# A change to a kernel

A Trainium2 kernel in Tile. Each change is traced through the code before it is run; then its result is given, and at the end why.

## The reference

~~~python
import jax, jax.numpy as jnp
from jax import lax
import numpy as np
D_MODEL = 1024
BATCH = 1
SEQ = 1024
DEPTH = 1
N_SB_HEADS = 8
SB_HEAD_DIM = 64
SB_WIDTH = N_SB_HEADS * SB_HEAD_DIM
POOL_WINDOWS = (2, 4, 8, 16)
N_POOL_GROUPS = len(POOL_WINDOWS)
POOL_GROUP_DIM = 128
POOL_WIDTH = N_POOL_GROUPS * POOL_GROUP_DIM
MIX_WIDTH = SB_WIDTH + POOL_WIDTH
IN_PROJ_WIDTH = 3 * SB_WIDTH + POOL_WIDTH
Q_BLOCK = 128
N_EXPERT_GROUPS = 4
EXPERTS_PER_GROUP = 4
N_EXPERTS = N_EXPERT_GROUPS * EXPERTS_PER_GROUP
TOP_K_IN_GROUP = 2
EXPERT_HIDDEN = 512
DEEPNORM_ALPHA = (2.0 * DEPTH) ** 0.25
DEEPNORM_BETA = (8.0 * DEPTH) ** -0.25
LN_EPS = 1e-5
N_MOD = 6
kernel_name = "hybrid_stickbreak_pool_hmoe_deepnorm_adaln"
def layer_norm(x, gain=None, bias=None):
    xf = x.astype(jnp.float32)
    mu = jnp.mean(xf, axis=-1, keepdims=True)
    var = jnp.mean(jnp.square(xf - mu), axis=-1, keepdims=True)
    y = (xf - mu) * lax.rsqrt(var + LN_EPS)
    if gain is not None:
        y = y * gain.astype(jnp.float32) + bias.astype(jnp.float32)
    return y.astype(x.dtype)
def stick_breaking_attention(q, k, v):
    seq = q.shape[2]
    scale = SB_HEAD_DIM ** -0.5
    outs = []
    for blk in range(seq // Q_BLOCK):
        start = blk * Q_BLOCK
        end = start + Q_BLOCK
        qb = q[:, :, start:end]
        kb = k[:, :, :end]
        vb = v[:, :, :end]
        z = jnp.einsum('bhqd,bhkd->bhqk', qb, kb).astype(jnp.float32) * scale
        q_pos = start + jnp.arange(Q_BLOCK)[:, None]
        k_pos = jnp.arange(end)[None, :]
        causal = k_pos < q_pos
        log_beta = jnp.where(causal, jax.nn.log_sigmoid(z), -jnp.inf)
        log_not_beta = jnp.where(causal, jax.nn.log_sigmoid(-z), 0.0)
        after = lax.cumsum(log_not_beta, axis=3, reverse=True) - log_not_beta
        att = jnp.exp(log_beta + after)
        outs.append(jnp.einsum('bhqk,bhkd->bhqd', att.astype(vb.dtype), vb))
    return jnp.concatenate(outs, axis=2)
def causal_pool_minus_self(xg, window):
    seq = xg.shape[1]
    xf = xg.astype(jnp.float32)
    cs = jnp.cumsum(xf, axis=1)
    lag = jnp.pad(cs, ((0, 0), (window, 0), (0, 0)))[:, :seq]
    count = jnp.minimum(jnp.arange(seq) + 1, window).astype(jnp.float32)
    mean = (cs - lag) / count[None, :, None]
    return (mean - xf).astype(xg.dtype)
def multiscale_pool(p, w_pool, pool_scale):
    b, s, _ = p.shape
    groups = [causal_pool_minus_self(p[..., g * POOL_GROUP_DIM:(g + 1) * POOL_GROUP_DIM], w)
              for g, w in enumerate(POOL_WINDOWS)]
    pooled = jnp.stack(groups, axis=2)
    mixed = jnp.einsum('bsgc,gce->bsge', pooled, w_pool).reshape(b, s, POOL_WIDTH)
    return mixed * pool_scale
def hierarchical_moe(u, w_rg, b_rg, w_re, b_re, w_gate, w_up, w_down):
    t, d = u.shape
    g_logits = (u @ w_rg).astype(jnp.float32) + b_rg.astype(jnp.float32)
    g_prob = jax.nn.softmax(g_logits, axis=-1)
    g_p, g_idx = lax.top_k(g_prob, 1)
    e_logits = ((u @ w_re).astype(jnp.float32) + b_re.astype(jnp.float32)).reshape(
        t, N_EXPERT_GROUPS, EXPERTS_PER_GROUP)
    e_sel = jnp.take_along_axis(e_logits, g_idx[:, :, None], axis=1)[:, 0]
    e_top, e_idx = lax.top_k(e_sel, TOP_K_IN_GROUP)
    e_w = jax.nn.softmax(e_top, axis=-1) * g_p
    expert_id = g_idx * EXPERTS_PER_GROUP + e_idx
    combine = jnp.sum(jax.nn.one_hot(expert_id, N_EXPERTS, dtype=jnp.float32) * e_w[..., None],
                      axis=1)
    y = jnp.zeros((t, d), jnp.float32)
    for e in range(N_EXPERTS):
        h = jax.nn.silu(u @ w_gate[e]) * (u @ w_up[e])
        y = y + combine[:, e:e + 1] * (h @ w_down[e]).astype(jnp.float32)
    return y.astype(u.dtype)
def setup_inputs(seed: int = 0) -> dict:
    key = jax.random.key(seed)
    ks = jax.random.split(key, 20)
    f32 = jnp.float32
    n = lambda k, shape, s: jax.random.normal(k, shape, f32) * s
    d = D_MODEL
    w_in = n(ks[4], (DEPTH, d, IN_PROJ_WIDTH), d ** -0.5)
    v_cols = jnp.zeros((IN_PROJ_WIDTH,), f32).at[2 * SB_WIDTH:3 * SB_WIDTH].set(1.0)
    w_in = w_in * (1.0 + (DEEPNORM_BETA - 1.0) * v_cols)
    return {
        "x": n(ks[0], (BATCH, SEQ, d), 1.0),
        "c": n(ks[1], (BATCH, d), 1.0),
        "w_ada": n(ks[2], (DEPTH, d, N_MOD * d), 0.1 * d ** -0.5),
        "b_ada": n(ks[3], (DEPTH, N_MOD * d), 0.01),
        "w_in": w_in,
        "w_pool": n(ks[5], (DEPTH, N_POOL_GROUPS, POOL_GROUP_DIM, POOL_GROUP_DIM), POOL_GROUP_DIM ** -0.5),
        "pool_scale": 1.0 + n(ks[6], (DEPTH, POOL_WIDTH), 0.05),
        "w_out": n(ks[7], (DEPTH, MIX_WIDTH, d), DEEPNORM_BETA * MIX_WIDTH ** -0.5),
        "ln1_g": 1.0 + n(ks[8], (DEPTH, d), 0.02),
        "ln1_b": n(ks[9], (DEPTH, d), 0.02),
        "w_router_group": n(ks[10], (DEPTH, d, N_EXPERT_GROUPS), d ** -0.5),
        "b_router_group": n(ks[11], (DEPTH, N_EXPERT_GROUPS), 0.01),
        "w_router_expert": n(ks[12], (DEPTH, d, N_EXPERTS), d ** -0.5),
        "b_router_expert": n(ks[13], (DEPTH, N_EXPERTS), 0.01),
        "w_gate": n(ks[14], (DEPTH, N_EXPERTS, d, EXPERT_HIDDEN), d ** -0.5),
        "w_up": n(ks[15], (DEPTH, N_EXPERTS, d, EXPERT_HIDDEN), DEEPNORM_BETA * d ** -0.5),
        "w_down": n(ks[16], (DEPTH, N_EXPERTS, EXPERT_HIDDEN, d), DEEPNORM_BETA * EXPERT_HIDDEN ** -0.5),
        "ln2_g": 1.0 + n(ks[17], (DEPTH, d), 0.02),
        "ln2_b": n(ks[18], (DEPTH, d), 0.02),
    }
def reference(x, c, w_ada, b_ada, w_in, w_pool, pool_scale, w_out, ln1_g, ln1_b,
              w_router_group, b_router_group, w_router_expert, b_router_expert,
              w_gate, w_up, w_down, ln2_g, ln2_b):
    b, s, d = x.shape
    heads = lambda t: t.reshape(b, s, N_SB_HEADS, SB_HEAD_DIM).transpose(0, 2, 1, 3)
    for layer in range(DEPTH):
        mod = jax.nn.silu(c) @ w_ada[layer] + b_ada[layer]
        shift1, scale1, gate1, shift2, scale2, gate2 = [m[:, None, :] for m in jnp.split(mod, N_MOD, axis=-1)]
        u = layer_norm(x) * (1.0 + scale1) + shift1
        proj = u @ w_in[layer]
        q, k, v, p = jnp.split(proj, [SB_WIDTH, 2 * SB_WIDTH, 3 * SB_WIDTH], axis=-1)
        o_sb = stick_breaking_attention(heads(q), heads(k), heads(v))
        o_sb = o_sb.transpose(0, 2, 1, 3).reshape(b, s, SB_WIDTH)
        o_pool = multiscale_pool(p, w_pool[layer], pool_scale[layer])
        mixed = jnp.concatenate([o_sb, o_pool], axis=-1) @ w_out[layer]
        x = layer_norm(DEEPNORM_ALPHA * x + (1.0 + gate1) * mixed, ln1_g[layer], ln1_b[layer])
        u = layer_norm(x) * (1.0 + scale2) + shift2
        y = hierarchical_moe(u.reshape(b * s, d), w_router_group[layer], b_router_group[layer],
                             w_router_expert[layer], b_router_expert[layer],
                             w_gate[layer], w_up[layer], w_down[layer]).reshape(b, s, d)
        x = layer_norm(DEEPNORM_ALPHA * x + (1.0 + gate2) * y, ln2_g[layer], ln2_b[layer])
    return x
_drawn_inputs = setup_inputs
def setup_inputs(seed=0):
    import zlib
    import numpy as np
    out = dict(_drawn_inputs(seed))
    spreads = {}
    factors = {'b_ada': 6.167,
     'pool_scale': 3.402,
     'ln1_g': 24.574,
     'ln1_b': 23.372,
     'b_router_group': 200.0,
     'b_router_expert': 200.0,
     'ln2_g': 23.757,
     'ln2_b': 23.998,
     'w_router_expert': 19.226,
     'w_router_group': 6.523,
     'w_gate': 5.814,
     'w_up': 5.431,
     'w_down': 5.434}
    for name, (base, spread) in spreads.items():
        noise = np.random.default_rng([zlib.crc32(name.encode()), seed]).standard_normal(out[name].shape)
        drawn = base * np.exp(spread * noise) if base else spread * noise
        out[name] = __import__('jax').numpy.asarray(drawn.astype(out[name].dtype))
    for name, factor in factors.items():
        out[name] = (out[name] * factor).astype(out[name].dtype)
    return out
~~~

## The kernel

This version passes the check below. Parts that the changes do not touch are left out, as marked.

~~~python
from contextlib import ExitStack
import numpy as np
import concourse.bass as bass
import concourse.tile as tile
from concourse import mybir
from concourse._compat import with_exitstack
F32 = mybir.dt.float32
F32R = mybir.dt.float32r
BF16 = mybir.dt.bfloat16
I32 = mybir.dt.int32
AF = mybir.ActivationFunctionType
OP = mybir.AluOpType
PSUM = bass.MemoryType.PSUM
DRAM = bass.MemoryType.DRAM
P = 128
S = 1024
D = 1024
NT = S // P
KC = D // P
HD = 64
HB = 64
PICK = (mybir.EngineType.Pool, lambda nc: nc.gpsimd)
HALF = (slice(0, HD), slice(HD, P))
TG = 2
NPAIR = 4
# ... lines 26 to 34 left out
L2 = 1
L4 = 2
NB = 2
PY = 1
PT = 0.0
NFILL = 47
NSB = NFILL - 2
# ... lines 42 to 47 left out
PRE = 0
# ... lines 49 to 55 left out
LS = 800
BS1 = 14
BR1 = 2
BS2 = 16
BR2 = 2
BATCH = ((1, 0), (3, 2), (5, 4), (6, 6), (7, 7))
ADA = (0, 2, 4, 6, 8, 11, 14, 17, 20)
# ... lines 63 to 74 stand in the diff
FL = 2
UP = tuple(range(8))
DN = tuple(range(7, -1, -1))
ORDERS = (UP, UP, DN, DN)
WINDOWS = (2, 4, 8, 16)
def row_bcast(ap, n, off=0):
    return bass.AP(tensor=ap.tensor, offset=ap.offset + off, ap=[[0, P], [1, n]])
@with_exitstack
def hybrid_layer(ctx: ExitStack, tc: tile.TileContext, x, c, w_ada, b_ada, w_qk, w_v, w_p, w_pool,
                 pool_scale, w_out, ln1_g, ln1_b, w_r, b_r, w_moe, ln2_g, ln2_b, eye, out):
    nc = tc.nc
    consts = ctx.enter_context(tc.tile_pool(name="consts", bufs=1))
    dram = ctx.enter_context(tc.tile_pool(name="dram", bufs=1, space=DRAM))
    pss = ExitStack()
    ps = pss.enter_context(tc.tile_pool(name="ps", bufs=2, space=PSUM))
    ybuf = dram.tile([S, D], F32, name="ybuf")
    u2d = dram.tile([S, D], F32, name="u2d")
# ... lines 92 to 96 left out
    ident = consts.tile([P, P], F32, name="ident")
    nc.sync.dma_start(ident, eye)
    tri = consts.tile([P, P], BF16, name="tri")
    nc.vector.tensor_scalar(tri, diff, 0.0, None, op0=OP.is_gt)
    mlim = consts.tile([P, P], F32, name="mlim")
    nc.vector.tensor_scalar(mlim, tri, -0.5, 3.0e38, op0=OP.add, op1=OP.mult)
    zcol = consts.tile([P, 1], F32, name="zcol")
    nc.gpsimd.memset(zcol, 0.0)
# ... lines 105 to 117 left out
    def after(a, b, c=mybir.DependencyClass.NoSync):
        tc.add_manual_dep(b.ins, a.ins.name, mybir.DependencyInfo(c, mybir.DependencyReason.DATA), reason="order")
    def layer_norm_stats(src, st):
# ... lines 121 to 126 left out
        nc.vector.tensor_scalar(rs, mv[:, 1:2], EPS, None, op0=OP.add)
        nc.gpsimd.tensor_tensor(rs, rs, nhalf, op=OP.pow)
        return mv[:, 0:1], rs
    low, attn, ph = ExitStack(), ExitStack(), ExitStack()
    hold = ctx.enter_context(tc.tile_pool(name="hold", bufs=1))
    arena = hold.tile([P, 4, D], F32, name="arena")
    mixT = hold.tile([P, KC, S], F32, name="mixT")
    if True:
        up = ph.enter_context(tc.tile_pool(name="up", side="right", bufs=1))
        uh = up.tile([P, KC, S], F32R, name="uh")
        ul = up.tile([P, KC, S], F32R, name="ul")
        wi = ph.enter_context(tc.tile_pool(name="wi", side="right", bufs=2))
        sgl = [None]
        def load_w(src, raw=None, m="av"):
            raw_first = raw is not None
            if raw is None:
# ... lines 143 to 145 left out
            if m[0] == "a":
                ih = nc.scalar.activation(h, raw, AF.Copy)
                if raw_first and SGA:
                    after(sgl[0], ih)
            elif m[0] == "v":
                nc.vector.tensor_copy(h, raw)
            else:
                nc.gpsimd.tensor_copy(h, raw)
            l = wi.tile([P, KC, P], F32R, name="wl")
            (nc.vector if m[1] == "v" else nc.gpsimd).tensor_sub(l, raw, h)
# ... lines 156 to 167 stand in the diff
            Q[cpair] = qk.tile([P, S], F32, name="q")
# ... lines 169 to 176 stand in the diff
                                           accum_out=mod[:, d:d + 1])
        with ExitStack() as p1:
            wvp = p1.enter_context(tc.tile_pool(name="wvp", side="right", bufs=1))
            wvl = wvp.tile([P, KC, 512], F32R, name="wvl")
            wvh = wvp.tile([P, KC, 512], F32R, name="wvh")
            def v_mm(pv, i, k):
                ts = slice(i * P, (i + 1) * P)
                nc.tensor.matmul(pv, uh[:, k, ts], wvh[:, k], start=k == 0, stop=False)
                nc.tensor.matmul(pv, uh[:, k, ts], wvl[:, k], start=False, stop=False)
                nc.tensor.matmul(pv, ul[:, k, ts], wvh[:, k], start=False, stop=k == KC - 1)
            def half_mm(k, n, zqk, pv):
                cs = slice(n * 512, (n + 1) * 512)
# ... lines 189 to 194 left out
            def modulate(k, n):
                cs = slice(n * 512, (n + 1) * 512)
                s1, h1 = mod[:, 8 + k:9 + k], mod[:, k:k + 1]
                nc.scalar.activation(uh[:, k, cs], xT[:, k, cs], AF.Identity, bias=h1, scale=s1)
                nc.vector.tensor_scalar(xT[:, k, cs], xT[:, k, cs], s1, h1, op0=OP.mult, op1=OP.add)
                (nc.vector if (k, n) in ULV else nc.gpsimd).tensor_sub(ul[:, k, cs], xT[:, k, cs], uh[:, k, cs])
            def accumulators():
                zqk, zv = ps.tile([P, 1024], F32, name="zz"), ps.tile([P, 1024], F32, name="zz")
                return zqk, [ps.tile([P, 512], F32, name="mm") for _ in range(2)] + [zv[:, :512], zv[:, 512:]]
            xT = mixT
            with ExitStack() as p0:
                adap = p0.enter_context(tc.tile_pool(name="adap", bufs=AB))
                st = p0.enter_context(tc.tile_pool(name="st", bufs=3))
# ... lines 208 to 210 left out
                nc.scalar.activation(sc, cc, AF.Sigmoid)
                nc.vector.tensor_mul(sc, sc, cc)
                cb = adap.tile([P, KC, P], F32, name="wada")
                nc.vector.tensor_copy(cb, sc[:, :, None].to_broadcast([P, KC, P]))
                pz = ps.tile([P, 1024], F32, name="zz")
                for k in range(KC):
                    nc.tensor.matmul(pz[:, k * P:(k + 1) * P], cb[:, k], ident, start=True, stop=True)
                if SGD:
                    nc.vector.tensor_copy(sg, pz)
                else:
                    sgl[0] = nc.scalar.activation(sg, pz, AF.Copy)
                def x_tile(i):
                    xt = arena[:, i] if i < 4 else adap.tile([P, D], F32, name="wada")
                    nc.sync.dma_start(xt, x[i * P:(i + 1) * P])
                    mean, rs = layer_norm_stats(xt, st)
                    nb = st.tile([P, 1], F32, name="nb")
                    if XN[i] != "a":
                        nc.vector.tensor_scalar(nb, mean, -1.0, None, op0=OP.mult)
                        eng = nc.gpsimd if XN[i] == "p" else nc.vector
                        eng.tensor_scalar(xt, xt, nb, rs, op0=OP.add, op1=OP.mult)
                    else:
                        nc.vector.tensor_scalar(nb, mean, rs, -1.0, op0=OP.mult, op1=OP.mult)
                        nc.scalar.activation(xt, xt, AF.Identity, bias=nb, scale=rs)
                    for g in range(2):
                        pt = ps.tile([P, 4, P], F32, name="tr")
                        for j in range(4):
                            nc.tensor.transpose(pt[:, j], xt[:, (4 * g + j) * P:(4 * g + j + 1) * P], ident)
                        dst = xT[:, 4 * g:4 * g + 4, i * P:(i + 1) * P]
                        if (i, g) in XD:
                            nc.vector.tensor_copy(dst, pt)
                        else:
                            ev = nc.scalar.activation(dst, pt, AF.Copy)
# ... lines 243 to 255 left out
                for k in range(KC):
# ... lines 257 to 260 left out
                    ada(8 + k, arena[:, k % 4] if k >= 4 else adap.tile([P, D], F32, name="wada"))
                    ada(k, adap.tile([P, D], F32, name="wada"))
# ... lines 263 to 267 left out
                    nc.scalar.activation(wvh[:, k], wvr, AF.Copy)
                    nc.gpsimd.tensor_sub(wvl[:, k], wvr, wvh[:, k])
                    nc.vector.tensor_scalar(mod[:, 8 + k:9 + k], mod[:, 8 + k:9 + k], 1.0, None, op0=OP.add)
# ... lines 271 to 274 left out
            V = ctx.enter_context(tc.tile_pool(name="vp", bufs=1)).tile([P, NPAIR, NT, P], F32, name="V")
            qk0 = low.enter_context(tc.tile_pool(name="qk0", bufs=1))
            qe, ke = new_q(0), new_k(0)
            def evacuate(n, zqk, pv):
                cs = slice(n * 512, (n + 1) * 512)
                qe(zqk[:, :512], cs)
                ke(zqk[:, 512:], cs)
                for i in range(4):
                    nc.scalar.activation(V[:, :, 4 * n + i], pv[i].rearrange("p (c t) -> p c t", c=NPAIR), AF.Copy)
# ... lines 284 to 286 left out
            zqk, pv = accumulators()
            for k in range(KC):
                modulate(k, 1)
                half_mm(k, 1, zqk, pv)
                for d in range(16 + ADA[k], 16 + ADA[k + 1]):
                    ada(d, arena[:, d % 4])
            evacuate(1, zqk, pv)
# ... lines 294 to 384 stand in the diff
            pT = pp.tile([P, S], F32, name="pT")
            wpl = pp.tile([P, P], F32, name="wpl")
            nc.sync.dma_start(wpl, w_pool[:, g])
            yield from proj_steps(wf, lambda p, cs: nc.scalar.activation(pT[:, cs], p, AF.Copy))
            side.append(pool_tail(g, pT, wpl))
        def pool_tail(g, pT, wpl):
            w = WINDOWS[g]
            cur, step = pT, 1
            sa = mixT[:, 4 + g]
            nc.gpsimd.tensor_copy(sa[:, S - 1:], pT[:, S - 1:])
            while step < w:
                n2 = S - step
                for a in range(0, n2, 344):
                    b = min(a + 344, n2)
                    nc.gpsimd.tensor_add(sa[:, a:b], cur[:, a:b], cur[:, a + step:b + step])
                cur = sa
                step *= 2
                yield
            for a in range(0, S, 512):
                cs = slice(a, a + 512)
                b = min(a + 512, S - w)
                nc.gpsimd.tensor_scalar(sa[:, a:b], sa[:, a:b], 1.0 / w, None, op0=OP.mult)
                if b < a + 512:
                    nc.gpsimd.tensor_mul(sa[:, b:S], sa[:, b:S], rcnt[:, 16 - w:])
# ... lines 409 to 411 left out
            for n in range(2):
                cs = slice(n * 512, (n + 1) * 512)
                pm = ps.tile([P, 512], F32, name="mm")
                nc.tensor.matmul(pm, wpl, sa[:, cs], start=True, stop=True)
                nc.scalar.activation(mixT[:, 4 + g, cs], pm, AF.Copy, scale=pscale[:, g:g + 1])
        side = []
        def proj_steps(wf, evac):
            h, l = wf
            for n in range(2):
                cs = slice(n * 512, (n + 1) * 512)
                po = ps.tile([P, 512], F32, name="mm")
# ... lines 423 to 429 left out
        def fillers():
            seq = FILL
            wn = w_first
            for n, f in enumerate(seq):
                wf = wn
                if n + 1 < len(seq):
                    wn = load_f(seq[n + 1])
                if isinstance(f, int):
                    yield from pool_group(f, wf)
# ... lines 439 to 480 stand in the diff
            nc.vector.tensor_scalar(mod[:, a:a + 8], mod[:, a:a + 8], 1.0, None, op0=OP.add)
        nc.vector.tensor_scalar(mod[:, 40:48], mod[:, 40:48], 1.0, None, op0=OP.add)
        pt = ps.tile([P, 512], F32, name="tr")
        nc.tensor.transpose(pt[:32, :P], mod[:, 16:48], ident)
        rowsb = consts.tile([P, P], F32, name="rowsb")
        nc.scalar.activation(rowsb[:32], pt[:32, :P], AF.Copy)
        nc.sync.dma_start(modrow[:], rowsb[:32])
        pps.close()
        ph.close()
    vrow = [V[:, r].rearrange("p n t -> p (n t)") for r in range(NPAIR)]
# ... lines 491 to 493 left out
    p3 = p3s.enter_context(tc.tile_pool(name="p3", side="right", bufs=1))
    wos = ExitStack()
    wo = wos.enter_context(tc.tile_pool(name="wo", side="right", bufs=1))
# ... lines 497 to 500 left out
    def load_wout(ks):
        for k in ks:
            wt = (vrow[0], vrow[1], sg)[k % 3]
            nc.sync.dma_start(wt, w_out[:, k])
            nc.scalar.activation(woh[:, k], wt, AF.Copy)
            (nc.gpsimd if k in WOP else nc.vector).tensor_sub(wol[:, k], wt, woh[:, k])
    load_wout(range(WO[0]))
# ... lines 508 to 530 left out
    L = rt.tile([P, NT, 20], F32, name="L")
# ... lines 532 to 534 left out
    for p, r in enumerate(TURNS):
# ... lines 536 to 540 left out
    for r in range(2):
        nc.gpsimd.iota(tok_i[:, r:r + 1], pattern=[[0, 1]], base=ORDERS[3][NT - 1 - r] * P - NOTOK, channel_multiplier=1)
    nc.vector.tensor_copy(tok, tok_i)
    pay = rt.tile([P, NT, 2, 2], F32, name="pay")
    for n, i in enumerate(ORDERS[3]):
        nc.gpsimd.iota(pay.bitcast(I32)[:, n, :, 0], pattern=[[0, 2]], base=i * P, channel_multiplier=1)
    slot = rt.tile([P, NT, 2], I32, name="slot")
    mcum = rt.tile([P, NT + 1, 16], BF16, name="mcum")
    nc.vector.memset(mcum[:, 0], 0.0)
    rank_of, cntf = L[0:1, 3, :ND], L[0:1, 4, :NE]
    perm, cntp = (L.bitcast(I32)[0:1, r, :ND] for r in (5, 6))
    nc.vector.memset(T, 0.0)
    nc.vector.memset(Ti[:, :, 0], NOTOK)
# ... lines 554 to 561 stand in the diff
        nc.vector.tensor_scalar(var, var, scale, EPS, op0=OP.mult, op1=OP.add)
        nc.gpsimd.tensor_tensor(var, var, nhalf, op=OP.pow)
    def square_sum(xt, nm):
        sq = p3.tile([P, 1], F32, name="sq", bufs=2)
        junk = p3.tile([P, D], BF16, name="junk")
        nc.scalar.activation(junk, xt, AF.Square, bias=nm, accum_out=sq)
        inv_std(sq, 1.0 / D)
        return sq
    def bn_sum(xt):
        bn = p3.tile([P, 2, 6], F32, name="bn")
        for h in range(2):
            nc.vector.bn_stats(bn[:, h], xt[:, h * 512:(h + 1) * 512])
        mv = p3.tile([P, 2], F32, name="mv", bufs=2)
        nc.vector.bn_aggr(mv, bn.rearrange("p a b -> p (a b)"))
        nc.vector.tensor_scalar(mv[:, 0:1], mv[:, 0:1], -1.0, None, op0=OP.mult)
        inv_std(mv[:, 1:2], 1.0)
        return mv[:, 0:1], mv[:, 1:2]
    def affine(xt, nm, rs, g, b, cut, order=lambda *a: None):
        v, p = slice(0, cut), slice(cut, D)
        order("d", nc.vector.scalar_tensor_tensor(xt[:, v], xt[:, v], nm, g[:, v], op0=OP.add, op1=OP.mult))
        nc.vector.scalar_tensor_tensor(xt[:, v], xt[:, v], rs, b[:, v], op0=OP.mult, op1=OP.add)
        order("p", nc.gpsimd.tensor_scalar(xt[:, p], xt[:, p], nm, rs, op0=OP.add, op1=OP.mult))
        nc.gpsimd.tensor_mul(xt[:, p], xt[:, p], g[:, p])
        nc.gpsimd.tensor_add(xt[:, p], xt[:, p], b[:, p])
    def wout_pre(n):
        ts = slice(order[n] * P, (order[n] + 1) * P)
        nc.sync.dma_start(XR[n % 3], x[ts])
        for ks in (slice(0, 3), slice(4, 8)):
            split_mix(n, ks)
    def split_mix(n, ks):
        ts = slice(order[n] * P, (order[n] + 1) * P)
        mh = MH[n % 2]
        nc.scalar.activation(mh[:, ks], mixT[:, ks, ts], AF.Copy)
        nc.vector.tensor_sub(ML[n % 2][:, ks], mixT[:, ks, ts], mh[:, ks])
    def wout_mm(n):
        ts = slice(order[n] * P, (order[n] + 1) * P)
        mh, ml, xt = MH[n % 2], ML[n % 2], XR[n % 3]
        split_mix(n, slice(3, 4))
        if n + 1 < NT:
# ... lines 601 to 604 left out
        hs = p3.tile([P, 2], F32, name="hs", bufs=2)
        ks = (0, 1, 2, 4, 5, 6, 7, 3)
        for h in range(2):
            cs = slice(h * 512, (h + 1) * 512)
            pm = ps.tile([P, 512], F32, name="mm")
            for k in ks:
                nc.tensor.matmul(pm, mh[:, k], woh[:, k, cs], start=k == ks[0], stop=False)
                nc.tensor.matmul(pm, mh[:, k], wol[:, k, cs], start=False, stop=False)
                nc.tensor.matmul(pm, ml[:, k], woh[:, k, cs], start=False, stop=k == ks[-1])
# ... lines 614 to 616 left out
            nc.vector.scalar_tensor_tensor(xt[:, cs], xt[:, cs], ALPHA, pm, op0=OP.mult, op1=OP.add,
                                           accum_out=hs[:, h:h + 1])
            yield
        last = n == NT - 1
        if last:
            nm, rs = bn_sum(xt)
        else:
            nm = p3.tile([P, 1], F32, name="nm", bufs=2)
            nc.vector.tensor_scalar(nm, hs[:, 0:1], hs[:, 1:2], -1.0 / D, op0=OP.add, op1=OP.mult)
            rs = square_sum(xt, nm)
        affine(xt, nm, rs, g1, b1, SPLIT)
        sx = p3.tile([P, 1], F32, name="sx", bufs=2)
        nc.scalar.activation(AX, xt, AF.Copy, scale=ALPHA, accum_out=sx)
        nc.sync.dma_start(ybuf[ts], AX)
        if last:
            nm, rs = bn_sum(xt)
        else:
            nm = p3.tile([P, 1], F32, name="nm", bufs=2)
            nc.vector.tensor_scalar(nm, sx, -1.0 / (D * ALPHA), None, op0=OP.mult)
            rs = square_sum(xt, nm)
        affine(xt, nm, rs, sc2, h2, SPLIT)
        nc.sync.dma_start(u2d[ts], xt)
    turned = []
    def wout_tail(n):
# ... lines 641 to 643 left out
        for g in range(2):
            if n >= NT - 2:
                pt = ps.tile([P, KC, P], F32, name="zz")[:, :4]
            else:
                pt = ps.tile([P, 4, P], F32, name="tr")
# ... lines 649 to 654 left out
        pr = ps.tile([P, 512], F32, name="tr")
# ... lines 656 to 659 left out
        pr2 = ps.tile([P, 512], F32, name="tr")
# ... lines 661 to 665 left out
    def route(j0, j1):
# ... lines 667 to 696 left out
        nc.scalar.activation(gy, gx, AF.Sigmoid, scale=-1.0)
# ... lines 698 to 715 left out
        pr = ps.tile([P, 512], F32, name="tr")
# ... lines 717 to 734 left out
        for j in range(j0, j1):
            for ch in range(2):
# ... lines 737 to 741 left out
                scatters.append(st)
# ... lines 743 to 746 left out
    def rank_experts(m):
        pc = ps.tile([P, 512], F32, name="tr")
        nc.tensor.matmul(pc[:, :16], ones, m, start=True, stop=True)
        key = L[0:1, 0, :ND]
        g = p3.tile([P, D], BF16, name="junk").bitcast(F32)[0:1, :ND * ND].rearrange("p (a b) -> p a b", a=ND)
        full = [1, ND, ND]
        nc.vector.scalar_tensor_tensor(key, pc[0:1, NS:16], 16.0, eidx[0:1, NS:], op0=OP.mult, op1=OP.add)
        nc.vector.tensor_tensor(g, key[:, None, :].to_broadcast(full), key[:, :, None].to_broadcast(full), op=OP.is_gt)
        nc.vector.tensor_reduce(rank_of, g, axis=mybir.AxisListType.X, op=OP.add)
    def by_place(out, v, g):
        full = [1, ND, ND]
        yield nc.vector.tensor_tensor(g, turn_of[:, :, None].to_broadcast(full), rank_of[:, None, :].to_broadcast(full),
                                op=OP.is_equal)
        nc.vector.tensor_mul(g, g, v[:, None, :].to_broadcast(full))
        with nc.allow_low_precision(reason="small integers"):
            nc.vector.tensor_reduce(out, g, axis=mybir.AxisListType.X, op=OP.add)
    placed = []
    def place(pr, junk, MP, M, i):
        t = lambda name, *sh, dt=F32: p3.tile([P, *sh], dt, name=name)
        X = mybir.AxisListType.X
        rank, row, blk, bo = t("rank", 2, dt=I32), t("row", 2, dt=I32), t("blk", 2, dt=I32), t("bo", 2, NT)
        nc.vector.tensor_mul(M, M, pr[:, None, :16].to_broadcast([P, 2, 16]))
        with nc.allow_low_precision(reason="ranks are small integers"):
            nc.vector.tensor_reduce(rank, M, axis=X, op=OP.add)
        nc.vector.tensor_scalar(row, rank, P - 1, None, op0=OP.bitwise_and)
        nc.vector.tensor_scalar(blk, rank, 7, None, op0=OP.logical_shift_right)
        nc.vector.tensor_tensor(bo, row_i[:, None, :NT].to_broadcast([P, 2, NT]),
                                blk[:, :, None].to_broadcast([P, 2, NT]), op=OP.is_equal)
        if not placed:
            placed.append(ps.tile([P, 512], F32, name="mm")[:, :2 * P].rearrange("p (s c) -> p s c", c=2))
        acc = placed[0]
        B = junk[:, P:3 * P].rearrange("p (b c) -> p b c", b=NT)
        hots = ((rowsb, t("hot", NT, 32)), (junk[:, :P], B))
        for ch, (A, B) in enumerate(hots):
            full = [P, NT, 32]
            nc.vector.tensor_tensor(A, row_i, row[:, ch:ch + 1].to_broadcast([P, P]), op=OP.is_equal)
            nc.vector.tensor_mul(B, bo[:, ch, :, None].to_broadcast(full),
                                 MP[:, ch].rearrange("p e c -> p (e c)")[:, None, :].to_broadcast(full))
            nc.tensor.matmul(acc.rearrange("p s c -> p (s c)"), A, B.rearrange("p b c -> p (b c)"),
                             start=ch == 0 and i == FIRST_PLACED, stop=ch == 1 and i == NT - 1)
        if i < NT - 1:
            return
        nc.vector.tensor_add(T[:, :, 1], T[:, :, 1], acc[:, :, 1])
        return nc.vector.tensor_tensor(Ti[:, :, 0], acc[:, :, 0], Ti[:, :, 0], op=OP.add)
    NL, NH = 11, 3
    RAW = [arena[:, 2 * a:2 * a + 2].rearrange("p a (c n) -> p (a c) n", n=512) for a in range(2)]
    RAW += [mixT[:, 2 * a:2 * a + 2].rearrange("p a (c n) -> p (a c) n", n=512) for a in range(4)]
    def load_group(m):
        e, g = divmod(m, NG)
        gs = slice(g * GRP, (g + 1) * GRP)
# ... lines 797 to 804 left out
    queue = []
    def advance_queue(n):
        while n > 0 and queue:
            if next(queue[0], queue) is queue:
                queue.pop(0)
            n -= 1
    pending = []
    def push(n):
        def gen():
            for i, _ in enumerate(wout_mm(n)):
                if i == RB and pending:
                    next(pending.pop(0))
                if n == NT - 1 and i == TB:
                    wout_tail(n - 1)
                yield
            if 1 <= n < NT - 1 or TB > 3:
                wout_tail(n - 1)
# ... lines 822 to 838 stand in the diff
    wos.close()
    attn.close()
    low.close()
    moe = ExitStack()
    ring = moe.enter_context(tc.tile_pool(name="ring", bufs=1))
    RAW += [ring.tile([P, GRP, 512], F32, name=f"raw{i}") for i in range(len(RAW), NL)]
    LR = [ring.tile([P, GRP, 512], F32R, name=f"LR{i}") for i in range(NH)]
# ... lines 846 to 850 left out
    while pending:
        next(pending.pop(0))
    wout_tail(NT - 1)
    ready = next(pending.pop(0))
    pc = ps.tile([P, 512], F32, name="tr")
    nc.tensor.matmul(pc[:, :16], ones, mcum[:, NT], start=True, stop=True)
# ... lines 857 to 862 left out
    nc.vector.tensor_scalar(nblk, cnt, P - 1, None, op0=OP.add)
# ... lines 864 to 866 left out
    ps = ctx.enter_context(tc.tile_pool(name="ps2", bufs=2, space=PSUM))
    act = moe.enter_context(tc.tile_pool(name="act", bufs=2))
# ... lines 869 to 876 left out
    def split_group(s):
        m = NG * (s // NSP) + s % NSP
        r, l, h = RAW[m % NL], LR[s % NH], HR[s % NH]
        for a in range(2):
            cs = slice(2 * a, 2 * a + 2)
            rnd = note("a", nc.scalar.activation(h[:, cs], r[:, cs], AF.Copy))
# ... lines 883 to 896 left out
    def gather(e, b, rows=P):
        return nc.gpsimd.indirect_dma_start(
            out=XG[2 if b else e % 2][:rows], out_offset=None, in_=u2d[:],
            in_offset=bass.IndirectOffsetOnAxis(ap=slots(e, b, rows)[0], axis=0),
            bounds_check=S - 1, oob_is_err=False)
    def prep(e):
        h, l = XA[e % 2]
        for g in range(2):
            pt = ps.tile([P, 4, P], F32, name="tr")
            for j in range(4):
                nc.tensor.transpose(pt[:, j], XG[e % 2][:, (4 * g + j) * P:(4 * g + j + 1) * P], ident)
            gs = slice(4 * g, 4 * g + 4)
            note("a", nc.scalar.activation(h[:, gs], pt, AF.Copy))
            note("d", nc.vector.tensor_sub(l[:, gs], pt, h[:, gs]))
    def prep_tail():
        for g in range(2):
            pt = ps.tile([P, 4, HB], F32, name="tr")
            for j in range(4):
                nc.tensor.transpose(pt[:, j], XG[2][:HB, (4 * g + j) * P:(4 * g + j + 1) * P], ident[:HB, :HB])
            note("a", nc.scalar.activation(xb[:, 4 * g:4 * g + 4], pt, AF.Copy))
    def fold(t, src):
        nc.scalar.activation(t, src[HB:], AF.Copy)
# ... lines 919 to 937 left out
    def fin_rs(i, nm, var):
        rs, nb = mod[:, 16 + i:17 + i], mod[:, 24 + i:25 + i]
# ... lines 940 to 945 left out
        nc.gpsimd.tensor_tensor(nb, nm, rs, op=OP.mult)
# ... lines 947 to 969 left out
    def expert(e, n_e):
# ... lines 971 to 995 left out
        def rest(t):
            if not last:
                return
            if t == 0:
                nc.sync.dma_start(gb[:, 0], row_bcast(ln2_g, D))
                nc.sync.dma_start(gb[:, 1], row_bcast(ln2_b, D))
                for i in range(NT):
                    whole_of_ybuf(nc.sync.dma_start(YT[i], ybuf[i * P:(i + 1) * P]))
            if t == 1:
                for b in range(2):
                    whole_of_ybuf(nc.gpsimd.indirect_dma_start(
                        out=XG[2 if b else e % 2][:cnts[b]], out_offset=None, in_=ybuf[:],
                        in_offset=bass.IndirectOffsetOnAxis(ap=slots(e, b, cnts[b])[0], axis=0),
                        bounds_check=S - 1, oob_is_err=False))
# ... lines 1010 to 1038 left out
        def turn(b, s):
            n = cnts[b]
            pt = ps.tile([P, 2, P], F32, name="tr")
            for j in range(2):
                nc.tensor.transpose(pt[:, j, :n], s[:, j * P:(j + 1) * P], ident[:n, :n])
            hh = act.tile([P, 2, P], F32, name="hh", bufs=4)[:, :, :n]
            note("a", nc.scalar.activation(hh, pt[:, :, :n], AF.Copy))
            hts[b].append(hh)
        pys = [[], []]
        whole = slice(0, 512)
        parts = [((0, whole), (1, whole))] * 2
        def down(b, g):
            for dh in range(2):
                if g == 0:
                    pys[b].append(ps.tile([P, 512], F32, name="mm", bufs=6))
# ... lines 1054 to 1064 left out
        def finish(b):
# ... lines 1066 to 1070 left out
            for (dh, cs), py in zip(parts[b], pys[b]):
                ys = slice(dh * 512 + cs.start, dh * 512 + cs.stop)
                if n == HB:
                    nc.scalar.activation(y[:n, ys], py[HB:], AF.Copy, scale=gate)
                    nc.vector.scalar_tensor_tensor(y[:n, ys], py[:HB], gate, y[:n, ys], op0=OP.mult, op1=OP.add)
                    nc.vector.tensor_mul(y[:n, ys], y[:n, ys], g2row[:n, ys])
                else:
                    nc.vector.scalar_tensor_tensor(y[:n, ys], py[:, cs], gate, g2row[:n, ys], op0=OP.mult, op1=OP.mult)
# ... lines 1079 to 1083 left out
            nc.vector.tensor_scalar(mv[:, 0:1], mv[:, 0:1], -1.0, None, op0=OP.mult)
            nc.vector.tensor_scalar(mv[:, 1:2], mv[:, 1:2], EPS, None, op0=OP.add)
            nc.gpsimd.tensor_tensor(mv[:, 1:2], mv[:, 1:2], nhalf[:n], op=OP.pow)
            affine(y[:n], mv[:, 0:1], mv[:, 1:2], gb[:n, 0], gb[:n, 1], LS)
        def emit(b):
# ... lines 1089 to 1093 left out
            for (dh, cs), py in zip(parts[b], pys[b]):
                ys = slice(dh * 512 + cs.start, dh * 512 + cs.stop)
                if n == HB:
                    nc.scalar.activation(y[:n, ys], py[HB:], AF.Copy, scale=gate)
                    nc.vector.scalar_tensor_tensor(y[:n, ys], py[:HB], gate, y[:n, ys], op0=OP.mult, op1=OP.add)
                    nc.vector.tensor_mul(y[:n, ys], y[:n, ys], g2row[:n, ys])
                else:
                    nc.vector.scalar_tensor_tensor(y[:n, ys], py[:, cs], gate, g2row[:n, ys], op0=OP.mult, op1=OP.mult)
        def send(b):
            n = cnts[b]
            sc = nc.gpsimd.indirect_dma_start(
                out=out if last else ybuf[:], out_offset=bass.IndirectOffsetOnAxis(ap=slots(e, b, n)[0], axis=0),
                in_=ys_[b][:n], in_offset=None, bounds_check=S - 1, oob_is_err=False,
                **({} if last else dict(compute_op=OP.add)))
            for o in stores if last else ():
                after(o, sc, mybir.DependencyClass.Sync)
            for o in sent[-1]:
                after(o, sc, mybir.DependencyClass.Sync)
            for o in prev:
                tc.declare_no_dep(sc.ins, o.ins, reason="tokens of one expert are distinct")
            prev.append(sc)
        rest(0)
        pa0 = gate_up(0)
        a0 = gated(0, pa0)
        rest(1)
        pa1 = gate_up(1, {MT: lambda: turn(0, a0)})
        a1 = gated(0, pa1)
        with tc.If(n_e > P):
            prep_tail()
            pb0 = gate_up_tail(0)
            b0 = gated(1, pb0)
            pb1 = gate_up_tail(1)
            turn(1, b0)
            b1 = gated(1, pb1)
            turn(1, b1)
        newest.clear()
        refill(range(NG * e, NG * e + 4))
        if not last:
            prep(e + 1)
        turn(0, a1)
        down(0, 0)
        down(0, 1)
        new_y(1)
        new_y(0)
        for _ in bulk if last else ():
            pass
# ... lines 1140 to 1148 left out
        sent.append(prev)
# ... lines 1150 to 1161 left out
    for e in range(NE):
        src = cnt[0:1, e:e + 1] if e < NS else cntp[0:1, e - NS:e - NS + 1]
        n_e = nc.values_load(src, min_val=0, max_val=S)
        if e == 0:
            scratch = act.tile([P, D], F32, name="y", bufs=1)[0:1, :2 * ND * ND].rearrange("p (r a b) -> p r a b", r=2, a=ND)
            for r, (o, v) in enumerate(((perm, eidx[0:1, NS:]), (cntp, cntf[:, NS:]))):
                calc = by_place(o, v, scratch[:, r])
                after(ready, next(calc))
                next(calc, None)
        expert(e, n_e)
    def overflow(e, b, done=None):
# ... lines 1173 to 1177 left out
        if done is not None:
            nc.vector.memset(idx[done], NOTOK)
        xo = XG[0]
        nc.gpsimd.indirect_dma_start(out=xo, out_offset=None, in_=u2d[:],
                                     in_offset=bass.IndirectOffsetOnAxis(ap=idx[:, 0:1], axis=0),
                                     bounds_check=S - 1, oob_is_err=False)
# ... lines 1184 to 1186 left out
        for g in range(2):
            pt = ps.tile([P, 4, P], F32, name="tr")
            for j in range(4):
                nc.tensor.transpose(pt[:, j], xo[:, (4 * g + j) * P:(4 * g + j + 1) * P], ident)
            nc.scalar.activation(xf[:, 4 * g:4 * g + 4], pt, AF.Copy)
        hT = XG[1][:, :512].rearrange("p (f t) -> p f t", t=P)
        for half in range(2):
            pg = ps.tile([P, 512], F32, name="mm", bufs=6)
# ... lines 1195 to 1199 left out
            pt = ps.tile([P, 2, P], F32, name="tr")
            for j in range(2):
                nc.tensor.transpose(pt[:, j], sg_[:, j * P:(j + 1) * P], ident)
            nc.scalar.activation(hT[:, 2 * half:2 * half + 2], pt, AF.Copy)
        y = act.tile([P, D], F32, name="y", bufs=1)
        for dh in range(2):
            cs = slice(dh * 512, (dh + 1) * 512)
            py = ps.tile([P, 512], F32, name="mm", bufs=6)
            for f in range(4):
                nc.tensor.matmul(py, hT[:, f], RAW[4 + f // 2][:, 2 * (f % 2) + dh], start=f == 0, stop=f == 3)
            nc.vector.scalar_tensor_tensor(y[:, cs], py, gate, g2row[:, cs], op0=OP.mult, op1=OP.mult)
# ... lines 1211 to 1214 left out
    with tc.If(top > P + HB):
        with tc.For_i(0, NE, 1) as e:
            nb = nc.values_load(nblk[0:1, bass.ds(e, 1)], min_val=0, max_val=NT)
# ... lines 1218 to 1265 left out
def kernel(**inputs):
# ... lines 1267 to 1271 left out
    for name in _INS:
        a = lay[name]
        arrays[f"in_{name}_dram"] = a
        args.append(nc.dram_tensor(f"in_{name}_dram", a.shape, mybir.dt.from_np(a.dtype), kind="ExternalInput").ap())
    args.append(nc.dram_tensor("out_0_dram", (S, D), F32, kind="ExternalOutput").ap())
# ... lines 1277 to 1280 left out
~~~

## The check

Each version is built for the chip and then run in the instruction-level simulator with its race detector on. The run must end, and the outputs must be finite and agree with the reference within bounds. A version can fail by a data race, a semaphore race, a deadlock, NaN or inf, wrong values, a read of memory that it has not written, or a refusal by the build. The simulator fills memory that was never written with NaN and refuses most reads of bytes that still belong to an earlier tile. Tile gives a tile its slot at its first write; tiles of one tag take their slots in the order in which the code first writes them, while other ready work may be reordered; a deadlock over slots is found when the kernel is built.

## Change 1, to the kernel above

~~~diff
--- before.py
+++ after.py
@@ -63,12 +63,12 @@
 AB = 6
 WB = 3
 XA0 = 4
-WO = (0, 3, 6, 8)
+WO = (0, 5, 8)
 WOP = (1, 3, 5, 7)
 WL = (0, 0)
 ULV = ()
 XL = ((), (), (4,), (5,), (6,), (), (7,), ())
-ADA2 = 4
+ADA2 = 2
 FILL = (3, "q1", "k1", 2, "q2", "k2", 1, "q3", 0, "k3")
 FS = 720
 FACT = (1, 3, 4, 5, 6, 7)
@@ -156,12 +156,8 @@
             return h, l
         def evac_q(q):
             return lambda p, cs: nc.scalar.activation(q[:, cs], p, AF.Copy, scale=HD ** -0.5)
-        def evac_k(*kk):
-            def f(p, cs):
-                for k, h, l in zip(kk, HALF, HALF[::-1]):
-                    nc.scalar.activation(k[h, cs], p[h], AF.Copy)
-                    nc.vector.tensor_sub(k[l, cs], p[h], k[h, cs])
-            return f
+        def evac_k(k):
+            return lambda p, cs: nc.scalar.activation(k[:, cs], p, AF.Copy)
         Q, K = {}, {}
         def new_q(cpair):
             qk = qk1 if cpair % 2 else qk0
@@ -169,8 +165,8 @@
             return evac_q(Q[cpair])
         def new_k(cpair):
             qk = qk1 if cpair % 2 else qk0
-            K[cpair] = (qk.tile([P, S], F32R, name="ka"), qk.tile([P, S], F32R, name="kb"))
-            return evac_k(*K[cpair])
+            K[cpair] = qk.tile([P, S], F32, name="k")
+            return evac_k(K[cpair])
         def ada(d, wt):
             nc.sync.dma_start(wt, w_ada[d])
             nc.vector.tensor_tensor_reduce(wt, wt, sg, 1.0, bada[:, d:d + 1], op0=OP.mult, op1=OP.add,
@@ -294,91 +290,63 @@
             w_first = load_f(FILL[0])
         qk1 = low.enter_context(tc.tile_pool(name="qk1", bufs=1))
         ap = attn.enter_context(tc.tile_pool(name="ap", bufs=4))
-        qsp = attn.enter_context(tc.tile_pool(name="qsp", bufs=1))
+        NN = [attn.enter_context(tc.tile_pool(name="n0", bufs=1)).tile([P, 2, S], F32, name="N0")]
         pps = ExitStack()
         pp = pps.enter_context(tc.tile_pool(name="pp", bufs=1))
-        npool = pps.enter_context(tc.tile_pool(name="npool", bufs=NB))
-        QS = []
-        for r in range(2):
-            q = qsp.tile([P, 4, P], F32R, name=f"qs{r}")
-            nc.vector.tensor_copy(q, zcol[:, :, None].to_broadcast([P, 4, P]))
-            QS.append(q)
-        def s0(cp, i):
+        NN.append(pp.tile([P, 2, S], F32, name="N1"))
+        ST = {}
+        def s1(cp, i):
+            nk = S - i * P
             ts = slice(i * P, (i + 1) * P)
-            qs = QS[(cp * NT + i) % 2]
-            q = Q[cp]
-            for hd, r in enumerate(HALF):
-                nc.scalar.activation(qs[r, 2 * hd], q[r, ts], AF.Copy)
-                nc.vector.tensor_sub(qs[r, 2 * hd + 1], q[r, ts], qs[r, 2 * hd])
-                nc.vector.tensor_copy(qs[HALF[1 - hd], 2 * hd], q[r, ts])
-        ST = {}
-        def s1(cp, i, hd):
+            cuts = (0, nk) if nk <= 512 else (0, nk // 2, nk)
+            zs = []
+            for c0, c1 in zip(cuts, cuts[1:]):
+                z = ps.tile([P, 2, 512], F32, name="zz")[:, :, :c1 - c0]
+                for hd, r in enumerate(HALF):
+                    nc.tensor.matmul(z[:, hd], Q[cp][r, ts], K[cp][r, i * P + c0:i * P + c1], start=True, stop=True)
+                zs.append((z, c0, c1))
+            u = units.index((cp, i))
+            ST[cp, i] = zs, arena[:, 2 * (u % 2):2 * (u % 2) + 2], NN[(u + 1) % 2 if u < 3 * NT else 0]
+        def s1b(cp, i):
             nk = S - i * P
-            qs = QS[(cp * NT + i) % 2]
-            kk = K[cp][hd]
-            a = max(0, 512 - nk // 2) if nk > 512 else 0
-            zz = ps.tile([P, 1024], F32, name="zz")[:, a:a + nk]
-            m = min(nk, 512 - a)
-            for c0, c1 in ((0, m), (m, nk)):
-                if c0 < c1:
-                    ks = slice(i * P + c0, i * P + c1)
-                    nc.tensor.matmul(zz[:, c0:c1], qs[:, 2 * hd], kk[:, ks], start=True, stop=False)
-                    nc.tensor.matmul(zz[:, c0:c1], qs[:, 2 * hd + 1], kk[:, ks], start=False, stop=True)
-            t = units.index((cp, i, hd))
-            if t < NSB:
-                E, N = arena[:, t % 4], npool.tile([P, S], F32, name="N")
-            else:
-                E, N = zz, arena[:, t % 4]
-                nc.gpsimd.memset(N[:, 0:1], 0.0)
-            ST[cp, i, hd] = (zz, E, N)
-        def s1b(cp, i, hd):
+            zs, E, N = ST[cp, i]
+            z0 = zs[0][0]
+            nc.vector.tensor_tensor(z0[:, :, :P], z0[:, :, :P], mlim[:, None, :].to_broadcast([P, 2, P]), op=OP.min)
+            for z, c0, c1 in zs:
+                n1 = min(c1, nk - 1)
+                nc.scalar.activation(N[:, :, c0 + 1:n1 + 1], z[:, :, :n1 - c0], AF.Sigmoid, scale=-1.0)
+                nc.scalar.activation(E[:, :, c0:c1], z, AF.Sigmoid)
+        def s2(cp, i):
             nk = S - i * P
-            zz, E, N = ST[cp, i, hd]
-            nc.vector.tensor_tensor(zz[:, :P], zz[:, :P], mlim, op=OP.min)
-            nc.scalar.activation(N[:, 1:nk], zz[:, :nk - 1], AF.Sigmoid, scale=-1.0)
-            nc.scalar.activation(E[:, :nk], zz, AF.Sigmoid)
-        def s2(cp, i, hd):
-            nk = S - i * P
-            zz, E, N = ST[cp, i, hd]
-            nc.vector.tensor_tensor_scan(N[:, 1:nk], N[:, 1:nk], zcol.to_broadcast([P, nk - 1]), 1.0, op0=OP.mult,
-                                         op1=OP.add)
-        def s3(cp, i, hd):
-            nk = S - i * P
-            zz, E, N = ST[cp, i, hd]
-            if E is zz:
-                nc.vector.tensor_mul(N[:, 1:nk], E[:, 1:nk], N[:, 1:nk])
-                ST[cp, i, hd] = (zz, N, N)
-                return
-            cut = max(1, int(nk * PT))
-            if cut > 1:
-                nc.gpsimd.tensor_mul(E[:, 1:cut], E[:, 1:cut], N[:, 1:cut])
-            nc.vector.tensor_mul(E[:, cut:nk], E[:, cut:nk], N[:, cut:nk])
+            zs, E, N = ST[cp, i]
+            for hd in range(2):
+                nc.vector.tensor_tensor_scan(N[:, hd, 1:nk], N[:, hd, 1:nk], zcol.to_broadcast([P, nk - 1]), 1.0,
+                                             op0=OP.mult, op1=OP.add)
+                nc.vector.tensor_mul(E[:, hd, 1:nk], E[:, hd, 1:nk], N[:, hd, 1:nk])
         evn = [0]
-        def s4(cp, i, hd):
+        def s4(cp, i):
             nb = NT - i
-            zz, E, N = ST[cp, i, hd]
-            ATs = []
-            for g in range(0, nb, 4):
-                n = min(4, nb - g)
-                AT = ap.tile([P, 4, P], F32, name="AT", bufs=4)
-                ATs.append(AT)
-                pt = ps.tile([P, 4, P], F32, name="tr")
-                for j in range(n):
-                    nc.tensor.transpose(pt[:, j], E[:, (g + j) * P:(g + j + 1) * P], ident)
-                evn[0] += 1
-                if evn[0] % 2 or cp == NPAIR - 1:
-                    nc.scalar.activation(AT[:, :n], pt[:, :n], AF.Copy)
-                else:
-                    nc.vector.tensor_copy(AT[:, :n], pt[:, :n])
-            ST[cp, i, hd] = ATs
-            if hd == 0:
-                return
+            E = ST.pop((cp, i))[1]
+            ATs = [[], []]
+            for hd in range(2):
+                for g in range(0, nb, 4):
+                    n = min(4, nb - g)
+                    AT = ap.tile([P, 4, P], F32, name="AT", bufs=4)
+                    ATs[hd].append(AT)
+                    pt = ps.tile([P, 4, P], F32, name="tr")
+                    for j in range(n):
+                        nc.tensor.transpose(pt[:, j], E[:, hd, (g + j) * P:(g + j + 1) * P], ident)
+                    evn[0] += 1
+                    if evn[0] % 2 or cp == NPAIR - 1:
+                        nc.scalar.activation(AT[:, :n], pt[:, :n], AF.Copy)
+                    else:
+                        nc.vector.tensor_copy(AT[:, :n], pt[:, :n])
             po = ps.tile([P, 512], F32, name="mm")
             for j in range(nb):
                 for h in range(2):
                     nc.tensor.matmul(po[h * HD:(h + 1) * HD, :P],
                                      V[:, cp, i + j, h * HD:(h + 1) * HD],
-                                     ST[cp, i, h][j // 4][:, j % 4], start=j == 0, stop=j == nb - 1)
+                                     ATs[h][j // 4][:, j % 4], start=j == 0, stop=j == nb - 1)
             nc.vector.tensor_copy(mixT[:, cp, i * P:(i + 1) * P], po[:, :P])
         def pool_group(g, wf):
             w = WINDOWS[g]
@@ -439,42 +407,38 @@
                 else:
                     cp = int(f[1])
                     yield from proj_steps(wf, new_k(cp) if f[0] == "k" else new_q(cp))
-        units = [(cp, i, hd) for cp in range(NPAIR)
-                 for i in ORDERS[cp] for hd in range(2)]
-        def step(t):
-            if t == 0:
-                s0(*units[0][:2])
-            if t < len(units):
-                s1(*units[t])
-            if 0 <= t - L2 < len(units):
-                s2(*units[t - L2])
-                s3(*units[t - L2])
-            if t < len(units):
-                s1b(*units[t])
-                if units[t][2] == 1 and t + 1 < len(units):
-                    s0(*units[t + 1][:2])
-            if 0 <= t - L4 < len(units):
-                s4(*units[t - L4])
+        units = [(cp, i) for cp in range(NPAIR) for i in ORDERS[cp]]
+        def step(u):
+            if u < len(units):
+                s1(*units[u])
+            if 0 < u <= len(units):
+                s2(*units[u - 1])
+            if u < len(units):
+                s1b(*units[u])
         fill = fillers()
-        total = 10 * 48 - PRE
-        nfill = NFILL
-        wsum = sum(NT - units[t][1] + 4 for t in range(nfill))
+        total = 10 * 48
+        nfill = 3 * NT
+        wsum = sum(NT - units[u][1] + 4 for u in range(nfill))
         done, acc = 0, 0.0
-        while done < PRE:
-            done += next(fill)
-        done = 0
-        for t in range(nfill):
-            step(t)
-            if t >= ADA2 and 16 + ADA[8] + t - ADA2 < 48:
-                ada(16 + ADA[8] + t - ADA2, mixT[:, 3 - t % 2])
-            if side and next(side[0], side) is side:
-                side.pop(0)
-            acc += (NT - units[t][1] + 4) / wsum * total
+        for u in range(nfill):
+            step(u)
+            for r in range(2):
+                d = 16 + ADA[8] + 2 * (u - ADA2) + r
+                if u >= ADA2 and d < 48:
+                    ada(d, mixT[:, 3 - r])
+                if side and next(side[0], side) is side:
+                    side.pop(0)
+            acc += (NT - units[u][1] + 4) / wsum * total
             while done < acc:
                 n = next(fill, None)
                 if n is None:
                     break
                 done += n
+            if u:
+                s4(*units[u - 1])
+        while side:
+            if next(side[0], side) is side:
+                side.pop(0)
         for _ in fill:
             pass
         for a in (16, 32):
@@ -554,8 +518,8 @@
     nc.sync.dma_start(table[:].rearrange("(p n) c -> p n c", p=P), T)
     scatters = []
     XR = [vrow[0], vrow[1], Q[2]]
-    MH = [p3.tile([P, KC, P], F32R, name="mh"), K[2][0].rearrange("p (k t) -> p k t", k=KC)]
-    ML = [p3.tile([P, KC, P], F32R, name="ml"), K[2][1].rearrange("p (k t) -> p k t", k=KC)]
+    MH = [p3.tile([P, KC, P], F32R, name=f"mh{r}") for r in range(2)]
+    ML = [p3.tile([P, KC, P], F32R, name="ml"), qk0.tile([P, KC, P], F32R, name="ml1", tag="k")]
     AX = sg
     order = ORDERS[3]
     def inv_std(var, scale):
@@ -822,17 +786,17 @@
             yield 1
         queue.append(gen())
     pushed = 0
-    for t in range(nfill, len(units) + L4):
-        step(t)
-        if t - nfill + 1 < len(WO):
-            load_wout(range(WO[t - nfill], WO[t - nfill + 1]))
-        if t == 6 * NT - 1 + L4:
+    for u in range(nfill, len(units) + 1):
+        step(u)
+        if u - nfill + 1 < len(WO):
+            load_wout(range(WO[u - nfill], WO[u - nfill + 1]))
+        advance_queue(8)
+        s4(*units[u - 1])
+        if u == nfill:
             wout_pre(0)
-        if t - L4 >= 3 * 2 * NT and units[t - L4][2] == 1:
+        else:
             push(pushed)
             pushed += 1
-        if queue:
-            advance_queue(4)
     for m in range(2):
         load_group(m)
     advance_queue(1000)
~~~

### Trace

**Step 1. The diff, hunk by hunk.**
- Constants: `WO` becomes (0, 5, 8) and `ADA2` becomes 2.
- `evac_k` / `new_k`: `K[cpair]` is now one F32 tile, tag "k", in qk0 or qk1, in place of two F32R tiles.
- Attention: qsp and npool go; N0 (attn) and N1 (pp), both [P, 2, S], arrive. `s0` and `s3` go, and a unit is now (cp, i) with both heads. The zz, tr and mm PSUM tags and `arena` are touched.
- Fill loop: 24 units, two ada loads and two `side` steps per trip, plus a drain of `side`.
- `MH` / `ML`: mh0, mh1 and ml in p3, and ml1 in qk0 under tag "k".
- Last loop: u runs 24 to 32, with new places for `load_wout`, `wout_pre(0)`, `push` and `advance_queue`.

**Step 2. Score matmuls in `s1`.** For nk = 1024, cuts = (0, 512, 1024); for nk = 640, (0, 320, 640); for nk = 128, (0, 128). Each z is [P, 2, 512] F32, so head 0 fills one 2 KiB bank and head 1 the next. The operands Q[cp][r] and K[cp][r] both start at partition 0 or both at 64, so the heads sit in different row tiles. The Trainium skill's PSUM page warns that different row tiles must not write one bank at the same time; `z[:, hd]` gives each its own bank. Output width is at most 512. F32 operands already feed the V matmul. This closes.

**Step 3. zz slots.** A unit takes at most two zz tiles, with two slots. `s1b(u)` is traced before `s1(u+1)`, so both slots have their last readers first. No cycle.

**Step 4. `s1b` and `s2` indices.** For nk = 1024, chunk 0 writes N columns 1..512 and chunk 1 has n1 = 1023, writing 513..1023. E gets 0..511 and 512..1023. For nk = 128, N gets 1..127. The scan and the multiply read 1:nk only, so unwritten column 0 of N is never read. The mask covers the first 128 columns of z0, whose narrowest width is 128. All bytes read have writers.

**Step 5. Reuse of N and E.** Unit 0 uses NN[1], unit 22 NN[1], unit 23 NN[0], and 24 onward NN[0]. `pps.close()` frees N1 after trip 23; `s2` of unit 22 ran in `step(23)`. Unit 23 crosses the close with N0, which is in attn. `step(24)` calls `s2(23)` before `s1b(24)` writes N0. E alternates between arena halves: `s1b(u+1)` rewrites the half of u-1, and `s4(u-1)` is traced earlier, in trip u. No stale half.

**Step 6. AT slots.** At nb = 8 a unit makes four AT tiles and the pool has four buffers. The po matmuls that free them come before the next unit's transposes. Enough.

**Step 7. Fillers.** Weights per head pair sum to 68, 204 in all, against total 480. At the end of u = 7 acc is 160, above the 144 at which q1 and k1 are complete. At the end of u = 15 it is 320, above 288 for q2 and k2. Pool 0 ends at 432; acc is about 426 at u = 21 and 452 at u = 22, so its tail enters `side` in trip 22, and `while side` finishes it after trip 23. The ten fillers make 480 and acc reaches 480 at u = 23, so the `while done < acc` loop of trip 23 completes k3 before `s1(24)`. The ada indices are 36, 37 at u = 2 and 46, 47 at u = 7, which is complete; the scratch rows mixT[:, 3] and mixT[:, 2] get attention output only later. In time.

**Step 8. Space and ml1.** The fill phase drops 8 KiB of K, 4 of qsp and 8 of npool and adds 16 of N, so it shrinks. The later phase loses 12 (K and qsp) and gains 8 of N0 and 4 of mh1, so it is level. ml1 is 4 KiB, like K[2], and its first write follows K[2]'s last read in `s1(23)`. Nothing here refuses.

**Step 9. Last loop, staging buffers.** `load_wout` stages through `wt = (vrow[0], vrow[1], sg)[k % 3]`. `XR = [vrow[0], vrow[1], Q[2]]`, so XR[0] and the staging buffer for k = 0, 3, 6 are the same bytes. Is every staging load traced before XR[0] takes x?
- u = 24: `load_wout(range(0, 5))` stages k = 0..4 through vrow[0], vrow[1], sg, vrow[0], vrow[1]. The queue is empty. `s4(23)` runs. Then `if u == nfill: wout_pre(0)` issues `nc.sync.dma_start(XR[n % 3], x[ts])`: x rows of tile order[0] = 7 go into vrow[0].
- u = 25: `u - nfill + 1` = 2 < 3, so `load_wout(range(5, 8))` runs. k = 5 uses sg; **k = 6 uses vrow[0]**, and `nc.sync.dma_start(wt, w_out[:, k])` overwrites the x tile. k = 7 uses vrow[1]. Then `s4(24)` and `push(0)`.
- u = 26: `advance_queue(8)` starts `wout_mm(0)`, where `xt = XR[0]` and `xt[:, cs]*ALPHA + pm` is formed.

In the old loop `load_wout` for k = 6, 7 ran at t = 49, and `wout_pre(0)` ran at t = 6 * 8 - 1 + 2 = 49, after it in the same trip. The move together with the two-part `WO` breaks that order.

**Step 10. Does anything restore x?** The printed DMA from x into XR is in `wout_pre` alone, called once for n = 0. Lines 601 to 604, under `if n + 1 < NT:`, are left out; that guard speaks of the next tile, and tile 1 uses XR[1]. Tile orders the two writes of vrow[0] by trace order, so this is no race: w_out chunk 6 lands last and is read. XR[1] is safe from k = 7, since the `wout_pre` for n = 1 can only be traced at u = 26 or later.

**Step 11. Consequence.** The 128 tokens of tile 7 get ALPHA times a w_out block in place of ALPHA * x. The entries have spread of a few hundredths, where x has about 1. The first layer norm still divides by a nonzero spread, so the values stay finite, but the residual is lost, and routing and outputs of these tokens are wrong.

**Step 12. Remaining places.** `push(0..7)` at u = 25..32 follows `s4` of the matching tile of pair 3, so `split_mix(n, slice(3, 4))` reads written data. All eight wo chunks are loaded by u = 25, before the first matmul at u = 26.

**Step 13. Weighing.** The overwrite of XR[0] is certain on every schedule, because it is an ordered write in trace order. No build refusal, cycle or unwritten read was found ahead of it. The forecast is a run that ends with finite outputs wrong for one 128-token tile.

Verdict before the run: it gives wrong values (chance of passing: 4 in 100).

### Result

The version gave wrong values.

~~~text
output 0 (1, 1024, 1024): relative error 3.744e-01 (under 2e-2 is asked for); farthest at (0, 57, 138): -89.10689544677734 for 40.73771667480469
~~~

## Trying a fix

Step 9 found it. Row 57 in the message is kernel row 1023 - 57 = 966, inside tile 7, if left-out host lines reverse the sequence, as is likely. The relative error 3.744e-01 suits one bad tile in eight. `wout_pre(0)` has to follow the staging of k = 6.

~~~diff
--- before.py
+++ after.py
@@ -793,7 +793,7 @@
         advance_queue(8)
         s4(*units[u - 1])
-        if u == nfill:
-            wout_pre(0)
-        else:
+        if u > nfill:
+            if pushed == 0:
+                wout_pre(0)
             push(pushed)
             pushed += 1
~~~

At u = 25 `load_wout(range(5, 8))` is now traced before `wout_pre(0)`, so x lands last in `vrow[0]`. `wout_mm(0)` first runs at u = 26, after `XR[0]` and the split chunks 0 to 2 and 4 to 7 have been written. No tile or space is added. The remaining risk is a second fault, perhaps in left-out lines, under the large error; nothing printed shows one. Chance of passing: 90 in 100.

The patched version passed the check.

The run confirms that the patched version passes the check; it was not run on a chip. The patch cures the fault: x now lands in `XR[0]` after the staging of k = 6. It gives up one trip of lead for the x load and the splits of `wout_pre(0)`. Another place is `WO = (0, 8)`, which would stage all eight chunks at u = 24; no run tested it. The reversed host layout is a guess at left-out lines.

## Why change 1 failed

One buffer under two names belongs to whichever write is later in program order: `vrow[0]` is both the staging buffer of k = 0, 3, 6 and `XR[0]`. The rule comes from the code. Tile's semaphores hold the writes in program order, so a chip would lose the same rows (not run). In the first kernel k = 6 and 7 were staged at t = 49, just before `wout_pre(0)` in the same trip.

The trace in hindsight. The forecast was right. Step 9 decided it, by running k = 6 through `[k % 3]` at u = 25, after `wout_pre(0)` at u = 24. The deciding parts of steps 7 and 8 hold on a recount: 425.9 and 451.8 for the fill sums at u = 21 and 22, and 20 KiB dropped against 16 added. Step 10 leans on left-out lines under `if n + 1 < NT:` for the absence of a reload and for the safety of XR[1]. The failing result is what the first predicts, and the patched version, which still stages k = 7 at u = 25, passed with the second. The spread of w_out, a few hundredths in step 11, comes to about 0.019, and the step's finite but wrong outcome is what the message shows.

To carry over. When a change moves a prefetch or regroups staged loads, list every name for each staging buffer and run the modulo index through each trip. A load traced after the new owner's write and before its last read of those bytes silently replaces its data, even when every access is ordered.
